# A change to a kernel

A Trainium2 kernel in raw Bass. Each change is traced through the code before it is run; then its result is given, and at the end why.

## The inputs

From the reference program:

~~~python
D_MODEL = 1024
BATCH = 1
SEQ = 256
DEPTH = 2
DEC_BATCH = 8
DEC_SEQ = 1
PAST_LEN = 2048
PAGE_SIZE = 128
MIX_DIM = 2 * D_MODEL
RWKV_DIM = MIX_DIM // 2
RWKV_HEAD = 64
RWKV_HEADS = RWKV_DIM // RWKV_HEAD
DECAY_LORA = 64
AAA_LORA = 64
GATE_LORA = 160
RWKV_PROJ = 3 * RWKV_DIM + DECAY_LORA + AAA_LORA + GATE_LORA
RWKV_GN_EPS = 64e-5
SC_DIM = MIX_DIM // 4
SC_WIDTH = 3
SC_PROJ = 3 * SC_DIM
SSM_DIM = MIX_DIM // 4
SSM_HEADDIM = 64
SSM_HEADS = SSM_DIM // SSM_HEADDIM
SSM_GROUPS = 2
SSM_STATE = 128
SSM_CONV = 4
SSM_CONV_DIM = SSM_DIM + 2 * SSM_GROUPS * SSM_STATE
SSM_PROJ = SSM_DIM + SSM_CONV_DIM + SSM_HEADS
SSD_CHUNK = 128
IN_COLS = RWKV_PROJ + SC_PROJ + SSM_PROJ
D_FF = 2816
NORM_EPS = 1e-6
kernel_name = 'hymba_rwkv7_shortconv_mamba2_macaron_step'
~~~

The reference program's inputs, by name, type and shape:

~~~text
x_prompt: float32 [1, 256, 1024]
x_sample: float32 [8, 1, 1024]
state_rwkv_shift: float32 [2, 8, 3360]
state_rwkv_wkv: float32 [2, 8, 16, 64, 64]
state_sc_buf: float32 [2, 8, 2, 512]
state_ssm_conv: float32 [2, 8, 3, 1024]
state_ssm: float32 [2, 8, 8, 64, 128]
norm_ffn1: float32 [2, 1024]
ffn1_w_in: float32 [2, 1024, 5632]
ffn1_w_out: float32 [2, 2816, 1024]
norm_mix: float32 [2, 1024]
w_in: float32 [2, 1024, 6440]
rwkv_mu: float32 [2, 3360]
rwkv_w0: float32 [2, 1024]
rwkv_w2: float32 [2, 64, 1024]
rwkv_a0: float32 [2, 1024]
rwkv_a2: float32 [2, 64, 1024]
rwkv_g2: float32 [2, 160, 1024]
rwkv_k_k: float32 [2, 1024]
rwkv_k_a: float32 [2, 1024]
rwkv_r_k: float32 [2, 16, 64]
rwkv_ln_w: float32 [2, 1024]
rwkv_ln_b: float32 [2, 1024]
sc_conv_w: float32 [2, 3, 512]
sc_norm: float32 [2, 512]
ssm_conv_w: float32 [2, 4, 1024]
ssm_conv_b: float32 [2, 1024]
ssm_dt_bias: float32 [2, 8]
ssm_A_log: float32 [2, 8]
ssm_D: float32 [2, 8]
ssm_norm: float32 [2, 512]
w_out: float32 [2, 2048, 1024]
norm_ffn2: float32 [2, 1024]
ffn2_w_in: float32 [2, 1024, 5632]
ffn2_w_out: float32 [2, 2816, 1024]
norm_final: float32 [1024]
~~~

## The kernel

This version passes the check below. Parts that the changes do not touch are left out, as marked.

~~~python
from contextlib import ExitStack
import numpy as np
import concourse.bass as bass
from concourse import mybir
F32 = mybir.dt.float32
F32R = mybir.dt.float32r
ALU = mybir.AluOpType
ACT = mybir.ActivationFunctionType
AX = mybir.AxisListType
P = 128
D = 1024
T = 256
NS = 8
N = T + NS
DEPTH = 2
KT = D // P
FF = 2816
FT = FF // P
HS = 64
RT = 8
RWKV_PROJ = 3 * D + 64 + 64 + 160
XT = 27
# ... lines 23 to 27 left out
MT = 2 * KT
# ... lines 29 to 63 left out
    at, where = 0, {}
# ... lines 65 to 73 left out
class Part:
    def __init__(self, program):
        self.program = program
        self.slot = next(program, None)
# ... lines 78 to 83 left out
class Stage:
    def __init__(self, nc, tag):
        self.nc, self.tag, self.ctx, self.sems, self.named = nc, tag, ExitStack(), [], {}
    def __enter__(self):
        return self
    def sem(self, name):
        s = self.ctx.enter_context(self.nc.semaphore(f"{self.tag}_{name}"))
        self.sems.append(s)
        return s
    def s(self, name):
        if name not in self.named:
            self.named[name] = self.sem(name)
        return self.named[name]
    def sb(self, name, shape, dt=F32):
        return self.ctx.enter_context(self.nc.sbuf_tensor(f"{self.tag}_{name}", shape, dt))
    def __exit__(self, *exc):
        if exc[0] is None:
            with self.nc.Block() as block:
                @block.gpsimd
                def _(pool):
                    numbers = sorted(s.num for s in self.sems)
                    starts = [n for n in numbers if n - 1 not in numbers]
                    ends = [n + 1 for n in numbers if n + 1 not in numbers]
                    for first, end in zip(starts, ends):
                        pool.sem_clear(range(first, end))
# ... lines 109 to 116 stand in the diff
            self.lo = [st.sb(f"lo{i}", [P, kp, P], F32R) for i in range(self.RING)]
        else:
            self.raw, self.hi, self.lo = buffers
        self.loaded = [st.sem(f"raw_loaded{i}") for i in range(raw_ring)]
        self.hi_ready = st.sem("hi_ready")
        self.lo_ready = [st.sem("lo_ready_pool"), st.sem("lo_ready_dve")]
        self.used = st.sem("half_used")
        self.on_dve = [n % 2 == 1 if on_dve is None else n in on_dve for n in range(len(halves))]
        self.last, self.landed, total = {}, [], [0] * raw_ring
# ... lines 126 to 150 stand in the diff
    def split_lo(self, eng, n):
        if n >= len(self.halves):
            return
        _, _, w, k = self.halves[n]
        eng.wait_ge(self.hi_ready, n + 1)
        eng.tensor_tensor(self.lo[n % self.RING][:, 0:k, 0:w], self._raw(n),
                          self.hi[n % self.RING][:, 0:k, 0:w].bitcast(F32), ALU.subtract).then_inc(self.lo_ready[self.on_dve[n]], 1)
    def product(self, pe, n, out, x_hi, x_lo, start=True, stop=True, ready=None, part=None):
        _, _, w, k = self.halves[n]
        pe.wait_ge(self.hi_ready, n + 1)
        pe.wait_ge(self.lo_ready[self.on_dve[n]], self.on_dve[:n + 1].count(self.on_dve[n]))
        hi, lo = self.hi[n % self.RING], self.lo[n % self.RING]
        part = range(k) if part is None else part
        for j in part:
            if ready is not None:
                ready(j)
            pe.matmul(out, hi[:, j, 0:w], x_hi[:, j], start=start and j == 0, stop=False)
            pe.matmul(out, hi[:, j, 0:w], x_lo[:, j], start=False, stop=False)
            mm = pe.matmul(out, lo[:, j, 0:w], x_hi[:, j], start=False, stop=stop and j == k - 1)
        if k - 1 in part:
            mm.then_inc(self.used, 1)
class Env:
    def const(self, name):
        at, n = CONST_WHERE[name]
# ... lines 175 to 177 left out
class Norm:
    def __init__(self, st, env, tag, gain, bank, h_hi, h_lo, rs, sq, rt, x_ready=None):
        self.env, self.gain, self.bank, self.x_ready = env, gain, bank, x_ready
        self.h_hi, self.h_lo, self.rs, self.sq, self.rt = h_hi, h_lo, rs, sq, rt
        sem = lambda name: st.sem(f"{tag}_{name}")
        self.hi_done, self.lo_done = sem("h_hi_done"), sem("h_lo_done")
        self.squared, self.folded, self.summed = sem("squared"), sem("squares_folded"), sem("mean_summed")
        self.rooted, self.inverted = sem("rooted"), sem("root_inverted")
    def act_hi(self, act, k):
        if self.x_ready is not None:
            act.wait_ge(self.x_ready, k + 1)
        act.activation(self.h_hi[:, k], self.env.x[:, k], ACT.Copy, scale=self.gain(k)).then_inc(self.hi_done, 1)
    def dve_lo(self, dve, k):
        dve.wait_ge(self.hi_done, k + 1)
        dve.scalar_tensor_tensor(out=self.h_lo[:, k], in0=self.env.x[:, k], scalar=self.gain(k), in1=self.h_hi[:, k].bitcast(F32),
                                 op0=ALU.mult, op1=ALU.subtract).then_inc(self.lo_done, 1)
    def act_square(self, act):
        if self.x_ready is not None:
            act.wait_ge(self.x_ready, KT)
        act.activation(self.sq[:], self.env.x[:], ACT.Square).then_inc(self.squared, 1)
    def dve_fold(self, dve):
        dve.wait_ge(self.squared, 1)
        for i, w in enumerate((4, 2, 1)):
            if i:
                dve.wait_ge(self.folded, i)
            dve.tensor_tensor(self.sq[:, 0:w], self.sq[:, 0:w], self.sq[:, w:2 * w], ALU.add).then_inc(self.folded, 1)
    def pe_mean(self, pe):
        pe.wait_ge(self.folded, 3)
        pe.matmul(self.env.ps[:, self.bank, 0:N], self.env.const("mean"), self.sq[:, 0], start=True, stop=True).then_inc(self.summed, 1)
    def act_root(self, act):
        act.wait_ge(self.summed, 1)
        act.activation(self.rt[:], self.env.ps[:, self.bank, 0:N], ACT.Sqrt, bias=self.env.eps[:, 0:1]).then_inc(self.rooted, 1)
    def dve_invert(self, dve):
        dve.wait_ge(self.rooted, 1)
        dve.reciprocal(self.rs[:], self.rt[:]).then_inc(self.inverted, 1)
    def pe_ready(self, pe):
        def ready(j):
# ... lines 215 to 220 stand in the diff
               ("gate_normed", [P, 2, N], F32), ("out_scaled", [P, 2, N], F32))
def ffn_pieces(w_in, w_out, layer, first_piece):
    wi = w_in[layer].rearrange("(k p) c -> p k c", p=P)
    wo = w_out[layer].rearrange("(k p) c -> p k c", p=P)
    pieces, halves = [], []
    for it in range(FT // 2):
        for part in range(2):
            c0 = part * FF + it * 2 * P
            pieces.append([((KT, 0, 2 * P), wi[:, :, c0:c0 + 2 * P])])
        for off in range(2):
            halves += [(first_piece + 2 * it, off * P, P, KT), (first_piece + 2 * it + 1, off * P, P, KT)]
    for c in range(KT // 2):
        for k0, kn in FFN_PARTS:
            halves += [(first_piece + len(pieces), off * P, P, kn) for off in range(2)]
# ... lines 235 to 243 stand in the diff
            self.buf[name] = place(f"{tag}_{name}", at, shape, dt)
            at += 4 * shape[1] * shape[2]
        sem = lambda name: st.sem(f"{tag}_{name}")
        self.gate_done, self.pr_done = sem("gate_normed_done"), sem("out_scaled_done")
        self.silu_done, self.hid_done = sem("silu_done"), sem("inner_done")
        self.ghi_done, self.glo_done, self.x_added = sem("hid_hi_done"), sem("hid_lo_done"), sem("x_added")
    def pool(self, pool):
        for n in range(self.base, self.base + FFN_OUT):
            if not self.ws.on_dve[n]:
                self.ws.split_lo(pool, n)
    def act(self, act):
        ws, base, buf = self.ws, self.base, self.buf
# ... lines 256 to 261 left out
        def hidden_hi(m):
            act.wait_ge(self.hid_done, m + 1)
            act.activation(g_hi[:, m], hid[:, m % 2], ACT.Copy).then_inc(self.ghi_done, 1)
# ... lines 265 to 280 left out
    def dve(self, dve):
        ws, base, buf, env, rs = self.ws, self.base, self.buf, self.env, self.norm.rs
        sg, hid, gn, pr, g_hi, g_lo = (buf[k] for k in ("silu_gate", "inner", "gate_normed", "out_scaled", "hid_hi", "hid_lo"))
        dve.wait_ge(self.norm.inverted, 1)
        def gate(m):
            dve.wait_ge(ws.used, base + 2 * m + 1)
# ... lines 287 to 296 left out
        def hidden_lo(m):
            dve.wait_ge(self.ghi_done, m + 1)
            dve.tensor_tensor(g_lo[:, m], hid[:, m % 2], g_hi[:, m].bitcast(F32), ALU.subtract).then_inc(self.glo_done, 1)
# ... lines 300 to 308 left out
        for mt in range(KT):
# ... lines 310 to 313 left out
            dve.wait_ge(ws.used, n + 1)
            if mt >= 2:
                dve.wait_ge(self.x_added, mt - 1)
            dve.tensor_tensor(pr[:, mt % 2], env.ps[:, mt % 4, 0:N], rs[:], ALU.mult).then_inc(self.pr_done, 1)
            dve.wait_ge(self.pr_done, mt + 1)
            dve.scalar_tensor_tensor(out=env.x[:, mt], in0=pr[:, mt % 2], scalar=0.5, in1=env.x[:, mt],
                                     op0=ALU.mult, op1=ALU.add).then_inc(self.x_added, 1)
# ... lines 321 to 324 left out
            if self.following is not None and mt % 2 == 0 and mt:
                self.following.dve_lo(dve, mt - 2)
                self.following.dve_lo(dve, mt - 1)
        if self.following is not None:
            self.following.dve_lo(dve, KT - 2)
            self.following.dve_lo(dve, KT - 1)
    def pe(self, pe):
        ws, base, env, norm = self.ws, self.base, self.env, self.norm
        g_hi, g_lo = self.buf["hid_hi"], self.buf["hid_lo"]
        for n in range(FFN_IN):
            m = n // 2
            if m >= 2:
# ... lines 337 to 343 stand in the diff
                self.side.pe(pe)
        for n in range(FFN_IN, FFN_OUT):
            i = n - FFN_IN
            c, part, off = i // 6, i // 2 % 3, i % 2
            mt, (k0, kn) = 2 * c + off, FFN_PARTS[i // 2 % 3]
            if part == 0:
                if mt >= 4:
                    pe.wait_ge(self.x_added, mt - 3)
# ... lines 352 to 357 left out
class Vectors:
    def __init__(self, st, env, layer, d, place, at):
        self.env = env
        sem = lambda name: st.sem(f"vec_{name}")
        self.rows = place("vector_rows", at, [P, 2, P])
        self.shift = place("shift_rows", at + 1024, [NS, XT * P])
        self.scb = place("sc_rows", at + 14848, [2 * NS, SC])
        self.conv = place("conv_rows", at + 16896, [3 * NS, D])
        self.zeroed, self.landed = sem("rows_zeroed"), sem("rows_landed")
        self.turned, self.copied, self.derived, self.a_done = sem("rows_turned"), sem("cols_copied"), sem("cols_derived"), sem("ssm_a_done")
        loads = []
        for which, group in ((0, ROWS_A), (1, ROWS_B)):
            for name, n in group:
                src = d[name][layer]
                row = COL[name] - which * P
                if name in ("rwkv_r_k", "sc_conv_w", "ssm_conv_w"):
                    src = src.rearrange("a b -> (a b)")
                full = n if name != "rwkv_mu" else n - 1
                loads.append((self.rows[row:row + full, which, :], src[0:full * P].rearrange("(r f) -> r f", f=P)))
                if full < n:
                    loads.append((self.rows[row + full:row + n, which, 0:RWKV_PROJ - full * P],
                                  src[full * P:RWKV_PROJ].rearrange("(r f) -> r f", r=1)))
        loads.append((self.shift[:, 0:RWKV_PROJ], d["state_rwkv_shift"][layer]))
        loads.append((self.scb[:], d["state_sc_buf"][layer].rearrange("b j f -> (b j) f")))
        loads.append((self.conv[:], d["state_ssm_conv"][layer].rearrange("b j f -> (b j) f")))
        for i, name in enumerate(("ssm_dt_bias", "ssm_A_log", "ssm_D")):
            loads.append((env.heads[:, i:i + 1], d[name][layer].rearrange("(h o) -> h o", o=1)))
        self.loads = loads
# ... lines 386 to 388 left out
    def sp(self, sp):
        sp.wait_ge(self.zeroed, 2)
        for dst, src in self.loads:
            sp.dma_start(dst, src).then_inc(self.landed, 16)
    def act(self, act):
        act.wait_ge(self.landed, 16 * len(self.loads))
        act.activation(self.env.heads[:, 3:4], self.env.heads[:, 1:2], ACT.Exp).then_inc(self.a_done, 1)
    def pe(self, pe):
        env, ps = self.env, self.env.ps
        ident = env.const("ident")
        nb = sum(n for _, n in ROWS_B)
        pe.wait_ge(self.landed, 16 * len(self.loads))
# ... lines 401 to 410 left out
        mm.then_inc(self.turned, 1)
    def dve(self, dve):
        env, ps = self.env, self.env.ps
        nb = sum(n for _, n in ROWS_B)
        dve.wait_ge(self.turned, 1)
        dve.tensor_copy(env.cols[:, 0:P + nb], ps[:, 4, 0:P + nb]).then_inc(self.copied, 1)
        dve.tensor_copy(env.shift[:], ps[:, 5, 0:XT * NS].rearrange("p (m b) -> p m b", b=NS)).then_inc(self.copied, 1)
        dve.tensor_copy(env.scb[:], ps[:, 4, 256:320].rearrange("p (m j) -> p m j", m=ST)).then_inc(self.copied, 1)
        dve.tensor_copy(env.conv[:], ps[:, 5, 256:448].rearrange("p (m j) -> p m j", m=8)).then_inc(self.copied, 1)
        dve.tensor_copy(env.dcol[:], ps[:, 4, 384:388]).then_inc(self.copied, 1)
        dve.wait_ge(self.copied, 5)
        dve.tensor_scalar(env.omu[:], env.col("rwkv_mu", 0, XT), -1.0, 1.0, ALU.mult, ALU.add).then_inc(self.derived, 1)
        dve.tensor_scalar(env.oka[:], env.col("rwkv_k_a", 0, RT), -1.0, 1.0, ALU.mult, ALU.add).then_inc(self.derived, 1)
        mu = env.col("rwkv_mu", 0, XT).unsqueeze(2).to_broadcast([P, XT, NS])
# ... lines 425 to 428 left out
def load_stage(nc, env, d):
    with Stage(nc, "load") as st:
        xp = st.sb("x_rows", [P, 2, D])
        xs = st.sb("x_sample_rows", [NS, D])
# ... lines 433 to 439 stand in the diff
                sp.dma_start(env.cst[:], d["cst"]).then_inc(cst_in, 16)
                sp.dma_start(xp[:], d["x_prompt"][0].rearrange("(a p) f -> p a f", p=P)).then_inc(rows_in, 16)
# ... lines 442 to 447 stand in the diff
                    pool.memset(env.eps[:, i:i + 1], v).then_inc(eps_set, 1)
            @block.tensor
            def _(pe):
                pe.wait_ge(cst_in, 16)
                pe.wait_ge(gains_in, 32)
                n = (DEPTH + 1) * KT
# ... lines 454 to 470 stand in the diff
        gain = env.gains[:, DEPTH * KT:]
        yp, ys = st.sb("y_rows", [P, 2, D]), st.sb("y_sample_rows", [NS, D])
        squared, summed, rooted = st.sem("squared"), st.sem("summed"), st.sem("rooted")
        ready, scaled = st.sem("rs_ready"), st.sem("y_scaled")
        turned, copied, stored = st.sem("y_turned"), st.sem("y_copied"), st.sem("y_stored")
        ps = env.ps
        with nc.Block() as block:
            @block.sync
            def _(sp):
                sp.wait_ge(copied, KT)
                sp.dma_start(d["y_prompt"][0].rearrange("(a p) f -> p a f", p=P), yp[:]).then_inc(stored, 16)
                sp.dma_start(d["y_sample"].rearrange("b a f -> (b a) f"), ys[:]).then_inc(stored, 16)
                sp.wait_ge(stored, 32)
            @block.scalar
            def _(act):
                act.activation(sq[:], env.x[:], ACT.Square).then_inc(squared, 1)
                act.wait_ge(summed, 1)
                act.activation(rt[:], ps[:, 6, 0:N], ACT.Sqrt, bias=env.eps[:, 0:1]).then_inc(rooted, 1)
            @block.tensor
            def _(pe):
                ident = env.const("ident")
                pe.wait_ge(squared, 1)
                for k in range(KT):
                    mm = pe.matmul(ps[:, 6, 0:N], env.const("mean"), sq[:, k], start=k == 0, stop=k == KT - 1)
                mm.then_inc(summed, 1)
                for k in range(KT):
                    pe.wait_ge(scaled, k + 1)
                    if k >= 2:
                        pe.wait_ge(copied, k - 1)
                    b = 3 * (k % 2)
                    for a in range(2):
                        pe.transpose(ps[:, b + a, 0:P], sq[:, k, a * P:(a + 1) * P], ident)
                    pe.transpose(ps[0:NS, b + 2, 0:P], sq[:, k, T:N], ident).then_inc(turned, 1)
            @block.vector
            def _(dve):
                dve.wait_ge(rooted, 1)
                dve.reciprocal(rs[:], rt[:]).then_inc(ready, 1)
                dve.wait_ge(ready, 1)
                for k in range(KT):
                    dve.scalar_tensor_tensor(out=sq[:, k], in0=env.x[:, k], scalar=gain[:, k:k + 1], in1=rs[:],
                                             op0=ALU.mult, op1=ALU.mult).then_inc(scaled, 1)
                for k in range(KT):
                    dve.wait_ge(turned, k + 1)
                    b = 3 * (k % 2)
                    dve.tensor_copy(yp[:, :, k * P:(k + 1) * P], ps[:, b:b + 2, 0:P])
                    dve.tensor_copy(ys[:, k * P:(k + 1) * P], ps[0:NS, b + 2, 0:P]).then_inc(copied, 1)
def conv_prompt(dve, s, dst, src, taps, width, done, first=0):
# ... lines 518 to 538 left out
ZONE = 78688
def front_stage(nc, env, mix, layer, d):
    with Stage(nc, f"front{layer}") as st:
        s, ps, at = st.s, env.ps, mix.place
# ... lines 543 to 545 left out
        A, B, CB, DB, EB = 3, 4, 5, 6, 7
        wi = d["w_in"][layer].rearrange("(k p) c -> p k c", p=P)
        SC0, Z0 = RWKV_PROJ, RWKV_PROJ + SC_PROJ
        X0 = Z0 + 512
        pieces, halves = ffn_pieces(d["ffn1_w_in"], d["ffn1_w_out"], layer, 0)
        base, ffn_count = len(halves), len(pieces)
        halves, tiles = halves + [(ffn_count, 0, 40, KT)], [("tail", 26)]
        pieces.append([((KT, 0, 32), wi[:, :, RWKV_PROJ - 32:RWKV_PROJ]), ((KT, 32, 8), wi[:, :, IN_COLS - 8:IN_COLS])])
        for kind, c0, first, count in (("xbc", X0, 0, 8), ("rwkv", 24 * P, 24, 2), ("z", Z0, 0, 4), ("x", SC0 + 1024, 0, 4),
                                       ("c", SC0 + 512, 0, 4), ("b", SC0, 0, 4), ("rwkv", 8 * P, 8, 8), ("rwkv", 0, 0, 8),
                                       ("rwkv", 16 * P, 16, 8)):
            for i in range(0, count, 2):
                halves += [(len(pieces), off * P, P, KT) for off in range(2)]
# ... lines 559 to 565 stand in the diff
        dt, dv, da = at("dt", 4096, [8, N]), at("dt_abs", 5152, [8, N]), at("dt_a", 6208, [8, N])
        cum, one_row = at("cum", 7264, [8, T]), at("one_row", 8320, [8, T])
        ctmp = at("c_gate", 9376, [P, 2, N])
# ... lines 569 to 584 left out
        sq, ym, acc, ctap = xa[:, 4:8], mix.ys[:, 4:8], mix.ys[:, 0:4], scn
# ... lines 586 to 588 left out
        nrm = at("kk_norm", 20736, [P, RT, N])
        fac, rk = at("key_factor", 63104, [P, 2, N]), at("r_k", 65216, [P, 2, N])
        lnb = at("ln_bias", 67328, [P, 1])
# ... lines 592 to 602 stand in the diff
        hs_in = d["state_ssm"][layer].rearrange("b (m h) p n -> m (h p) b n", h=2)
        hs_out = d["s_ssm"][layer].rearrange("b (m h) p n -> m (h p) b n", h=2)
        with nc.Block() as block:
            @block.sync
            def _(sp):
                def side(sp):
                    yield 4
                    sp.wait_ge(ffn.x_added, KT)
                    for m in range(4):
                        sp.dma_start(hst[:, m], hs_in[m]).then_inc(s("state_in"), 16)
                    yield 31
                    for m in range(2):
                        sp.wait_ge(s("hst_done"), m + 1)
                        sp.dma_start(hs_out[m], hst[:, m]).then_inc(s("state_out"), 16)
                    sp.wait_ge(s("xde_done"), 2)
                    sp.wait_ge(s("hfin_ps"), 1)
                    sp.dma_start(wa2[0:64, :], d["rwkv_w2"][layer]).then_inc(s("lora_in"), 16)
                    sp.dma_start(wa2[64:P, :], d["rwkv_a2"][layer]).then_inc(s("lora_in"), 16)
                    sp.dma_start(g2[:], d["rwkv_g2"][layer][0:P]).then_inc(s("lora_in"), 16)
                    sp.dma_start(g2b[:], d["rwkv_g2"][layer][P:160]).then_inc(s("lora_in"), 16)
                    yield 35
# ... lines 624 to 634 stand in the diff
                sp.wait_ge(s("state_out"), 64)
                sp.wait_ge(s("hfin_stored"), 16)
                sp.wait_ge(s("rows_stored"), 64)
            @block.gpsimd
            def _(pool):
                vec.pool(pool)
                pool.memset(prev[:, :, 0:1], 0.0).then_inc(zeroed, 1)
                pool.memset(mix.xs[:, XT - 1], 0.0).then_inc(zeroed, 1)
                pool.memset(last[:, XT - 1], 0.0).then_inc(zeroed, 1)
                ffn.pool(pool)
                ws.split_lo(pool, base)
                ws.split_lo(pool, base + 2)
                pool.wait_ge(ffn.x_added, KT)
# ... lines 648 to 650 left out
                def side(pool):
# ... lines 652 to 677 left out
            def _(act):
# ... lines 679 to 692 left out
                def side(act):
# ... lines 694 to 743 left out
                    for m in range(4):
# ... lines 745 to 749 left out
                        for b in range(NS):
                            act.activation(outer[:, b], ps[:, B + b // 4, (b % 4) * P:(b % 4 + 1) * P], ACT.Copy,
                                           scale=xs_dt[:, m, b:b + 1]).then_inc(s("outer_in"), 1)
# ... lines 753 to 767 left out
                    act.activation(sc_rows[:], ps[0:18, A, :], ACT.Copy).then_inc(s("rows_done"), 1)
                    for a in range(2):
                        act.activation(cv_rows[:, a * 512:(a + 1) * 512], ps[0:27, DB + a, :], ACT.Copy).then_inc(s("rows_done"), 1)
# ... lines 771 to 780 left out
                    for p in range(RT):
                        yield 40 + p
                        if p == 4:
# ... lines 784 to 786 left out
                            act.activation(nrm[:], nrm[:], ACT.Ln, scale=LN_SCALE).then_inc(s("norm_ln"), 1)
# ... lines 788 to 790 left out
                            act.activation(nrm[:], nrm[:], ACT.Exp, scale=-0.5, bias=lnb[:, 0:1]).then_inc(s("norm_inv"), 1)
                            act.activation(sc_root[:], sc_root[:], ACT.Exp, scale=-0.5).then_inc(s("norm_inv"), 1)
                            act.activation(root[:], root[:], ACT.Exp, scale=-0.5).then_inc(s("norm_inv"), 1)
                        gates(p)
                    yield 48
                    act.wait_ge(s("cum_sum"), RT)
                    act.wait_ge(s("lora_ps"), 3 * RT)
# ... lines 798 to 805 stand in the diff
                ws.split_hi(act, 2)
                ws.split_hi(act, 3)
                norm1.act_root(act)
                ffn.act(act)
                norm2.act_square(act)
                norm2.act_root(act)
                act.wait_ge(zeroed, 6)
                more = Part(side(act))
                for n, (kind, m) in enumerate(tiles):
                    more.go(n)
                    ws.split_hi(act, base + n + 4)
                    if kind in ("rwkv", "tail"):
                        q, w = order.index(m), P if kind == "rwkv" else 32
                        act.wait_ge(evicted, n + 1)
                        act.activation(mix.xs[0:w, m], prev[0:w, q % 2, 1:1 + N], ACT.Copy,
                                       scale=env.omu[0:w, m:m + 1]).then_inc(kept, 1)
                        act.activation(last[0:w, m], prev[0:w, q % 2, T:T + 9], ACT.Copy).then_inc(last_in, 1)
                more.finish()
            @block.vector
            def _(dve):
# ... lines 826 to 837 left out
                def evict(n, kind, m):
                    bank = ps[:, n % 3, 0:N]
                    dve.wait_ge(ws.used, base + n + 1)
# ... lines 841 to 872 left out
                def side(dve):
# ... lines 874 to 909 left out
                    for j in range(4):
                        yield 14 + 2 * j
                        for h in (2 * j, 2 * j + 1):
                            c0 = (h % 2) * T
# ... lines 914 to 1026 left out
                    for slot in range(40, 52):
# ... lines 1028 to 1047 left out
                        if slot == 47:
                            normed_keys(1)
                        if slot == 48:
# ... lines 1051 to 1054 left out
                        if slot == 49:
                            minus_b(1)
                        if slot == 50:
# ... lines 1058 to 1068 stand in the diff
                norm2.dve_fold(dve)
                norm2.dve_invert(dve)
                dve.wait_ge(norm2.inverted, 1)
                dve.wait_ge(zeroed, 6)
                dve.wait_ge(vec.derived, 4)
                more = Part(side(dve))
# ... lines 1075 to 1089 left out
            def _(pe):
# ... lines 1091 to 1096 left out
                def side(pe):
# ... lines 1098 to 1197 left out
                    for slot in range(39, 51):
                        yield slot
                        if slot < 47:
# ... lines 1201 to 1207 left out
                            pe.matmul(ps[:, A, 0:N], wa2[0:64, c], mix.xs[0:64, 24], start=True, stop=True).then_inc(s("lora_ps"), 1)
                            pe.matmul(ps[:, DB, 0:N], wa2[64:P, c], mix.xs[64:P, 24], start=True, stop=True).then_inc(s("lora_ps"), 1)
                            pe.matmul(ps[:, EB, 0:N], g2[:, c], mix.xs[:, 25], start=True, stop=False)
                            pe.matmul(ps[:, EB, 0:N], g2b[:, c], mix.xs[0:32, 26], start=False, stop=True).then_inc(s("lora_ps"), 1)
# ... lines 1212 to 1229 left out
                for n in range(H):
                    if n >= 3:
                        pe.wait_ge(evicted, n - 2)
                    else:
                        pe.wait_ge(ffn.x_added, n + 5)
                    if n == 3:
                        pe.wait_ge(s("dt_in"), 1)
                    ws.product(pe, base + n, ps[0:halves[base + n][2], n % 3, 0:N], h_hi, h_lo,
                               ready=norm2.pe_ready(pe) if n == 0 else None)
                    if n == 1:
                        norm2.pe_mean(pe)
                    more.go(n)
                more.finish()
class Mix:
    pass
def mix_stages(nc, env, layer, d):
# ... lines 1246 to 1255 stand in the diff
        mix.y_hi, mix.y_lo = rounded("y_hi", xs_at, 16), rounded("y_lo", xs_at, 0)
        with ExitStack() as zone:
            base = aligned(nc.sbuf_base)
            zone.enter_context(nc.sbuf_tensor(f"zone_{layer}", [P, ZONE // 4], F32))
            def place(name, offset, shape, dt=F32):
                return nc.alloc_sbuf_tensor_at(f"{name}_{layer}", shape, dt, offset=base + offset)
            mix.place = place
            mix.kkn = place("kk_normed", 12288, [P, RT, N])
            mix.cum = place("cum_decay", 29184, [P, RT, NCH, C + 1])
            mix.sws = place("decay_gate_sample", 37504, [P, RT, NS])
            mix.nb = place("minus_b", 37760, [P, RT, N])
# ... lines 1267 to 1273 left out
def back_stage(nc, env, mix, layer, d):
    LV, V = len(LEVELS), 5
    KK, DEC, MB, KEY, REC = range(V)
    with Stage(nc, f"back{layer}") as st:
        s, ps, at = st.s, env.ps, mix.place
        base2 = (nc.sbuf_base + 31) // 32 * 32
        def over(name, offset, shape, dt=F32):
# ... lines 1281 to 1309 left out
        first, levels = env.const("first"), env.const("levels")
# ... lines 1311 to 1321 left out
        T1B, UB, GB, WB, EB = 0, 1, 3, 5, 6
        head, dev = env.const("head"), r
        w_out = d["w_out"][layer].rearrange("(k p) c -> p k c", p=P)
        pieces, halves = [], []
# ... lines 1326 to 1329 left out
        OUT_HALVES = len(halves)
        ffn_pcs, ffn_halves = ffn_pieces(d["ffn2_w_in"], d["ffn2_w_out"], layer, len(pieces))
        pieces, halves = pieces + ffn_pcs, halves + ffn_halves
        ws = Stream(st, KT, pieces, halves, raw_ring=3, buffers=(
# ... lines 1334 to 1338 left out
        short_hi, short_lo, y_hi, y_lo, rstd = mix.short_hi, mix.short_lo, mix.y_hi, mix.y_lo, v
        norm3 = Norm(st, env, "ffn2", lambda k: env.col("norm_ffn2", k), 7, over("ffn2_h_hi", 54912, [P, KT, N], F32R),
                     over("ffn2_h_lo", 63360, [P, KT, N], F32R), over("ffn2_rs", 71808, [P, N]),
# ... lines 1342 to 1348 stand in the diff
                row_mem = d["row_scratch"]
                sp.wait_ge(s("turned"), 2)
# ... lines 1351 to 1359 left out
                for m in range(RT):
# ... lines 1361 to 1364 left out
                    for n, used in ((KK, 1), (DEC, 3), (MB, 4), (KEY, 0), (REC, 7)):
                        if n == KEY:
                            sp.wait_ge(s("key_row_used"), m + 1)
                        else:
                            sp.wait_ge(s("step"), STEPS * m + used)
# ... lines 1370 to 1374 left out
                    if m + 2 < RT:
                        sp.wait_ge(s("stored"), 16 * (m + 1))
# ... lines 1377 to 1382 stand in the diff
                def weigh(p):
                    b4 = p % 4
# ... lines 1385 to 1409 left out
                def short_split_lo(q):
                    pool.wait_ge(s("short_hi"), q + 1)
                    c = slice(2 * q, 2 * q + 2)
                    pool.tensor_tensor(short_lo[:, c], mix.ys[:, c], short_hi[:, c].bitcast(F32), ALU.subtract).then_inc(s("short_lo"), 1)
# ... lines 1414 to 1447 left out
            def _(act):
# ... lines 1449 to 1476 left out
                def state_copy(p, c):
                    n = 4 * p + c
                    act.wait_ge(s("st_ps"), n + 1)
                    act.activation(state_at[:, c], ps[:, EB + c % 2, G0 + c // 2 * C:G0 + c // 2 * C + C], ACT.Copy,
                                   scale=cend[:, p, c:c + 1]).then_inc(s("st_in"), 1)
# ... lines 1482 to 1638 left out
            def _(dve):
# ... lines 1640 to 1778 left out
                    dve.tensor_tensor(env.x[:, mt], ps[:, OUT_BANK[mt], 0:N], env.x[:, mt], ALU.add).then_inc(s("x_added"), 1)
# ... lines 1780 to 1787 left out
            def _(pe):
                def turn(p, part):
                    pe.wait_ge(s("masked"), 2 * p + 1 + part)
                    src = [b_k(p)[:, 0], b_k(p)[:, 1]] if part == 0 else [v[:, p], a_r(p)[:, 0]]
# ... lines 1792 to 2034 left out
                def ready(j):
                    pe.wait_ge(s("y_hi"), j + 1)
                    pe.wait_ge(s("y_lo"), j + 1)
                for mt in range(KT):
                    ws.product(pe, KT + mt, ps[:, OUT_BANK[mt], 0:N], y_hi, y_lo, start=False, stop=True,
                               ready=ready if mt == 0 else None)
# ... lines 2041 to 2048 left out
def trunk(nc, d):
    with ExitStack() as ctx:
        def sb(name, shape, dt=F32):
            return ctx.enter_context(nc.sbuf_tensor(name, shape, dt))
        env = Env()
        env.cst = sb("cst", [P, sum(n for _, n in CONST_WHERE.values())])
        env.x = sb("x", [P, KT, N])
        env.eps = sb("eps", [P, 3])
        env.cols = sb("cols", [P, NCOLS])
        env.omu = sb("one_minus_mu", [P, XT])
        env.oka = sb("one_minus_ka", [P, RT])
        env.shift = sb("shift_state", [P, XT, NS])
        env.scb = sb("sc_state", [P, ST, 2 * NS])
        env.conv = sb("conv_state", [P, 8, 3 * NS])
        env.heads = sb("ssm_heads", [8, 5])
# ... lines 2064 to 2069 stand in the diff
            mix_stages(nc, env, layer, d)
        final_stage(nc, env, d)
def kernel(**inputs):
# ... lines 2073 to 2088 left out
~~~

## The check

Each version is built for the chip and then run in the instruction-level simulator with its race detector on. The run must end, and the outputs must be finite and agree with the reference within bounds. A version can fail by a data race, a semaphore race, a deadlock, NaN or inf, wrong values, a read of memory that it has not written, or a refusal by the build. The simulator fills memory that was never written with NaN and refuses most reads of bytes that still belong to an earlier tile.

## Change 1, to the kernel above

~~~diff
--- before.py
+++ after.py
@@ -109,8 +109,8 @@
         self.ctx.close()
 class Stream:
     RING = 4
-    def __init__(self, st, kp, pieces, halves, raw_ring=4, on_dve=None, buffers=None):
-        self.pieces, self.halves, self.raw_ring = pieces, halves, raw_ring
+    def __init__(self, st, kp, pieces, halves, raw_ring=4, on_dve=None, buffers=None, resident=()):
+        self.pieces, self.halves, self.raw_ring, self.resident = pieces, halves, raw_ring, resident
         if buffers is None:
             self.raw = [st.sb(f"raw{i}", [P, kp, 2 * P]) for i in range(raw_ring)]
             self.hi = [st.sb(f"hi{i}", [P, kp, P], F32R) for i in range(self.RING)]
@@ -126,25 +126,30 @@
         for n, h in enumerate(halves):
             self.last[h[0]] = n
         for p, dmas in enumerate(pieces):
-            total[p % raw_ring] += 16 * len(dmas)
-            self.landed.append(total[p % raw_ring])
+            slot = (p - len(resident)) % raw_ring
+            total[slot] += 16 * len(dmas) if p >= len(resident) else 0
+            self.landed.append(total[slot])
     def load(self, sp, p):
-        if p >= self.raw_ring:
+        if p >= self.raw_ring + len(self.resident):
             n = max(self.last[q] for q in range(p - self.raw_ring + 1)) + 1
             sp.wait_ge(self.hi_ready, n)
             for eng in range(2):
                 if self.on_dve[:n].count(eng):
                     sp.wait_ge(self.lo_ready[eng], self.on_dve[:n].count(eng))
+        slot = (p - len(self.resident)) % self.raw_ring
         for (k, c0, w), src in self.pieces[p]:
-            sp.dma_start(self.raw[p % self.raw_ring][:, 0:k, c0:c0 + w], src).then_inc(self.loaded[p % self.raw_ring], 16)
+            sp.dma_start(self.raw[slot][:, 0:k, c0:c0 + w], src).then_inc(self.loaded[slot], 16)
     def _raw(self, n):
         p, c0, w, k = self.halves[n]
-        return self.raw[p % self.raw_ring][:, 0:k, c0:c0 + w]
+        if p < len(self.resident):
+            return self.resident[p][:, 0:k, c0:c0 + w]
+        return self.raw[(p - len(self.resident)) % self.raw_ring][:, 0:k, c0:c0 + w]
     def split_hi(self, act, n):
         if n >= len(self.halves):
             return
         p, _, w, k = self.halves[n]
-        act.wait_ge(self.loaded[p % self.raw_ring], self.landed[p])
+        if p >= len(self.resident):
+            act.wait_ge(self.loaded[(p - len(self.resident)) % self.raw_ring], self.landed[p])
         if n >= self.RING:
             act.wait_ge(self.used, n - self.RING + 1)
         act.activation(self.hi[n % self.RING][:, 0:k, 0:w], self._raw(n), ACT.Copy).then_inc(self.hi_ready, 1)
@@ -215,6 +220,24 @@
             pe.wait_ge(self.hi_done, j + 1)
             pe.wait_ge(self.lo_done, j + 1)
         return ready
+class NextInput:
+    def __init__(self, st, env, layer, x_ready=None):
+        self.env, self.layer, self.x_ready = env, layer, x_ready
+        self.hi_done, self.lo_done, self.weights_in = st.sem("next_h_hi_done"), st.sem("next_h_lo_done"), st.sem("next_weights_in")
+    def gain(self, k):
+        return self.env.gains[:, self.layer * KT + k:self.layer * KT + k + 1]
+    def act_hi(self, act, k):
+        act.wait_ge(self.x_ready, k + 1)
+        act.activation(self.env.in_hi[:, k], self.env.x[:, k], ACT.Copy, scale=self.gain(k)).then_inc(self.hi_done, 1)
+    def dve_lo(self, dve, k):
+        dve.wait_ge(self.hi_done, k + 1)
+        dve.scalar_tensor_tensor(out=self.env.in_lo[:, k], in0=self.env.x[:, k], scalar=self.gain(k), in1=self.env.in_hi[:, k].bitcast(F32),
+                                 op0=ALU.mult, op1=ALU.subtract).then_inc(self.lo_done, 1)
+    def sp_weights(self, sp, w_in):
+        wi = w_in[self.layer].rearrange("(k p) c -> p k c", p=P)
+        for part in range(2):
+            sp.dma_start(self.env.first_raw[part][:], wi[:, :, part * FF:part * FF + 2 * P]).then_inc(self.weights_in, 16)
+        sp.wait_ge(self.weights_in, 32)
 FFN_PARTS = ((0, 8), (8, 7), (15, 7))
 FFN_IN, FFN_OUT = 2 * FT, 2 * FT + 3 * KT
 FFN_BUFFERS = (("hid_hi", [P, FT, N], F32R), ("hid_lo", [P, FT, N], F32R), ("silu_gate", [P, 2, N], F32), ("inner", [P, 2, N], F32),
@@ -235,9 +258,9 @@
             pieces.append([((kn, 0, 2 * P), wo[:, k0:k0 + kn, c * 2 * P:(c + 1) * 2 * P])])
     return pieces, halves
 class Ffn:
-    def __init__(self, st, env, tag, ws, base, norm, place, bank_free, following=None, side=None, mean_after=1):
+    def __init__(self, st, env, tag, ws, base, norm, place, bank_free, following=None, side=None, mean_after=1, h_made=False):
         self.env, self.ws, self.base, self.norm, self.bank_free = env, ws, base, norm, bank_free
-        self.following, self.side, self.mean_after = following, side, mean_after
+        self.following, self.side, self.mean_after, self.h_made = following, side, mean_after, h_made
         at = 0
         self.buf = {}
         for name, shape, dt in FFN_BUFFERS:
@@ -337,7 +360,7 @@
                 pe.wait_ge(self.hid_done, m - 1)
             elif self.bank_free is not None:
                 self.bank_free(pe, n)
-            ws.product(pe, base + n, env.ps[:, n % 4, 0:N], norm.h_hi, norm.h_lo, ready=norm.pe_ready(pe) if n == 0 else None)
+            ws.product(pe, base + n, env.ps[:, n % 4, 0:N], norm.h_hi, norm.h_lo, ready=norm.pe_ready(pe) if n == 0 and not self.h_made else None)
             if n == self.mean_after:
                 norm.pe_mean(pe)
             if self.side is not None and n == 18:
@@ -433,7 +456,8 @@
         cst_in, rows_in, turned = st.sem("cst_in"), st.sem("rows_in"), st.sem("x_turned")
         gains = st.sb("gain_rows", [(DEPTH + 1) * KT, P])
         gains_in, gains_turned = st.sem("gains_in"), st.sem("gains_turned")
-        eps_set, copied = st.sem("eps_set"), st.sem("x_copied")
+        eps_set, copied, gains_copied = st.sem("eps_set"), st.sem("x_copied"), st.sem("gains_copied")
+        first = NextInput(st, env, 0, x_ready=copied)
         with nc.Block() as block:
             @block.sync
             def _(sp):
@@ -442,6 +466,7 @@
                 sp.dma_start(xs[:], d["x_sample"].rearrange("b a f -> (b a) f")).then_inc(rows_in, 16)
                 sp.dma_start(gains[0:DEPTH * KT], d["norm_ffn1"].rearrange("l (r f) -> (l r) f", f=P)).then_inc(gains_in, 16)
                 sp.dma_start(gains[DEPTH * KT:], d["norm_final"].rearrange("(r f) -> r f", f=P)).then_inc(gains_in, 16)
+                first.sp_weights(sp, d["ffn1_w_in"])
             @block.gpsimd
             def _(pool):
                 for i, v in enumerate((NORM_EPS, GN_EPS, 1.0)):
@@ -454,17 +479,29 @@
                 pe.transpose(env.ps[:, KT - 1, N:N + n], gains[:], env.const("ident")[0:n, 0:n]).then_inc(gains_turned, 1)
                 pe.wait_ge(rows_in, 32)
                 for k in range(KT):
+                    if k == KT - 1:
+                        pe.wait_ge(gains_copied, 1)
                     for a in range(2):
                         pe.transpose(env.ps[:, k, a * P:(a + 1) * P], xp[:, a, k * P:(k + 1) * P], env.const("ident"))
                     pe.transpose(env.ps[:, k, T:N], xs[:, k * P:(k + 1) * P],
                                  env.const("ident")[0:NS, 0:NS]).then_inc(turned, 1)
+            @block.scalar
+            def _(act):
+                act.wait_ge(gains_copied, 1)
+                for k in range(KT):
+                    first.act_hi(act, k)
             @block.vector
             def _(dve):
-                for k in range(KT):
-                    dve.wait_ge(turned, k + 1)
-                    dve.tensor_copy(env.x[:, k], env.ps[:, k, 0:N]).then_inc(copied, 1)
                 dve.wait_ge(gains_turned, 1)
-                dve.tensor_copy(env.gains[:], env.ps[:, KT - 1, N:N + (DEPTH + 1) * KT]).then_inc(copied, 1)
+                dve.tensor_copy(env.gains[:], env.ps[:, KT - 1, N:N + (DEPTH + 1) * KT]).then_inc(gains_copied, 1)
+                for k in range(KT + 2):
+                    if k < KT:
+                        dve.wait_ge(turned, k + 1)
+                        dve.tensor_copy(env.x[:, k], env.ps[:, k, 0:N]).then_inc(copied, 1)
+                    if k >= 2:
+                        if k == 2:
+                            dve.wait_ge(gains_copied, 1)
+                        first.dve_lo(dve, k - 2)
 def final_stage(nc, env, d):
     with Stage(nc, "fin") as st:
         sq, rt, rs = st.sb("fin_sq", [P, KT, N]), st.sb("fin_root", [P, N]), st.sb("fin_rs", [P, N])
@@ -559,7 +596,7 @@
                 tiles += [(kind, first + i), (kind, first + i + 1)]
                 pieces.append([((KT, 0, 2 * P), wi[:, :, c0 + i * P:c0 + (i + 2) * P])])
         H = len(tiles)
-        ws = Stream(st, KT, pieces, halves, raw_ring=3, on_dve={0, *range(1, len(halves), 2),
+        ws = Stream(st, KT, pieces, halves, raw_ring=3, resident=env.first_raw, on_dve={0, *range(1, len(halves), 2),
                                                                     *range(base + 4, base + 14, 2), *range(base + 48, base + H, 2)})
         order = [m for kind, m in tiles if kind in ("rwkv", "tail")]
         xdt = at("xdt", 0, [P, 2, 8, HS])
@@ -592,11 +629,11 @@
         r, k, v = mix.xs[:, 0:8], mix.xs[:, 8:16], mix.xs[:, 16:24]
         h_hi, h_lo = st.sb("h_hi", [P, KT, N], F32R), st.sb("h_lo", [P, KT, N], F32R)
         rs = st.sb("norm_rs", [P, N])
-        norm1 = Norm(st, env, "ffn1", lambda k: env.gains[:, layer * KT + k:layer * KT + k + 1], EB, h_hi, h_lo,
+        norm1 = Norm(st, env, "ffn1", lambda k: env.gains[:, layer * KT + k:layer * KT + k + 1], EB, env.in_hi, env.in_lo,
                      at("ffn1_rs", 75904, [P, N]), at("ffn1_squares", 23232, [P, KT, N]), at("ffn1_root", 31680, [P, N]))
         vec = Vectors(st, env, layer, d, at, 54912)
         norm2 = Norm(st, env, "mix", lambda k: env.col("norm_mix", k), A, h_hi, h_lo, rs, xa, ctmp[:, 0])
-        ffn = Ffn(st, env, "ffn1", ws, 0, norm1, at, None, following=norm2, side=vec, mean_after=2)
+        ffn = Ffn(st, env, "ffn1", ws, 0, norm1, at, None, following=norm2, side=vec, mean_after=1, h_made=True)
         norm2.x_ready = ffn.x_added
         zeroed, evicted, kept, last_in = st.sem("zeroed"), st.sem("evicted"), st.sem("kept"), st.sem("last_in")
         shifted, samples = st.sem("shifted"), st.sem("samples_shifted")
@@ -624,11 +661,11 @@
                     for m in range(2, 4):
                         sp.wait_ge(s("hst_done"), m + 1)
                         sp.dma_start(hs_out[m], hst[:, m]).then_inc(s("state_out"), 16)
-                for p in range(3):
+                for p in range(2, 5):
                     ws.load(sp, p)
                 vec.sp(sp)
                 more = Part(side(sp))
-                for p in range(3, len(pieces)):
+                for p in range(5, len(pieces)):
                     ws.load(sp, p)
                     more.go(2 * (p - ffn_count) - 9)
                 more.finish()
@@ -798,8 +835,6 @@
                     for i, sign in enumerate((-DECAY, DECAY)):
                         act.activation(mix.pq0[:, i], mix.cum[:, 0], ACT.Exp, scale=sign).then_inc(s("first_pq"), 1)
                     act.activation(mix.vecs[:, :, 1], mix.sws[:], ACT.Exp, scale=-DECAY).then_inc(s("vecs"), 1)
-                for k1 in range(KT):
-                    norm1.act_hi(act, k1)
                 ws.split_hi(act, 0)
                 ws.split_hi(act, 1)
                 norm1.act_square(act)
@@ -1058,11 +1093,9 @@
                             for m in range(4):
                                 dve.scalar_tensor_tensor(out=ym[:, m], in0=ym[:, m], scalar=env.col("ssm_norm", m), in1=root[:, m // 2],
                                                          op0=ALU.mult, op1=ALU.mult).then_inc(s("ssm_scaled"), 1)
-                for k1 in range(KT):
-                    norm1.dve_lo(dve, k1)
                 ws.split_lo(dve, 0)
+                ws.split_lo(dve, 1)
                 norm1.dve_fold(dve)
-                ws.split_lo(dve, 1)
                 ws.split_lo(dve, 3)
                 norm1.dve_invert(dve)
                 ffn.dve(dve)
@@ -1246,10 +1279,7 @@
     mix = Mix()
     with ExitStack() as ctx:
         aligned = lambda a: (a + 31) // 32 * 32
-        xs_at = aligned(nc.sbuf_base)
-        mix.xs = ctx.enter_context(nc.sbuf_tensor(f"xs_{layer}", [P, XT, N], F32))
-        ys_at = aligned(nc.sbuf_base)
-        mix.ys = ctx.enter_context(nc.sbuf_tensor(f"y_short_{layer}", [P, MT - RT, N], F32))
+        xs_at, ys_at, mix.xs, mix.ys = env.xs_at, env.ys_at, env.xs, env.ys
         def rounded(name, address, first):
             return nc.alloc_sbuf_tensor_at(f"{name}_{layer}", [P, RT, N], F32R, offset=address + 4 * N * first)
         mix.short_hi, mix.short_lo = rounded("short_hi", xs_at, 8), rounded("short_lo", ys_at, 0)
@@ -1342,7 +1372,10 @@
                      over("ffn2_squares", 23232, [P, KT, N]), over("ffn2_root", 31680, [P, N]), x_ready=s("x_added"))
         def out_bank_free(pe, n):
             pe.wait_ge(s("x_added"), (3, 4, 5, 1)[n])
-        ffn = Ffn(st, env, "ffn2", ws, OUT_HALVES, norm3, over, out_bank_free)
+        norm4 = NextInput(st, env, layer + 1) if layer + 1 < DEPTH else None
+        ffn = Ffn(st, env, "ffn2", ws, OUT_HALVES, norm3, over, out_bank_free, following=norm4)
+        if norm4 is not None:
+            norm4.x_ready = ffn.x_added
         with nc.Block() as block:
             @block.sync
             def _(sp):
@@ -1377,6 +1410,9 @@
                         sp.dma_start(state[:, m % 2], sin[m + 2]).then_inc(s(f"state{m % 2}_in"), 16)
                 for p in range(3, len(pieces)):
                     ws.load(sp, p)
+                if norm4 is not None:
+                    sp.wait_ge(ws.used, OUT_HALVES)
+                    norm4.sp_weights(sp, d["ffn1_w_in"])
                 sp.wait_ge(s("stored"), 16 * RT)
             @block.gpsimd
             def _(pool):
@@ -2064,6 +2100,13 @@
         env.dcol = sb("ssm_d", [P, 4])
         env.gains = sb("gains", [P, (DEPTH + 1) * KT])
         env.ps = ctx.enter_context(nc.psum_tensor("ps", [P, 8, 512], F32))
+        env.xs_at = (nc.sbuf_base + 31) // 32 * 32
+        env.xs = sb("xs", [P, XT, N])
+        env.ys_at = (nc.sbuf_base + 31) // 32 * 32
+        env.ys = sb("y_short", [P, MT - RT, N])
+        carried = lambda name, at, cols, dt: nc.alloc_sbuf_tensor_at(name, [P, KT, cols], dt, offset=at)
+        env.in_hi, env.in_lo = carried("in_h_hi", env.xs_at, N, F32R), carried("in_h_lo", env.xs_at + 4 * KT * N, N, F32R)
+        env.first_raw = [carried("first_raw0", env.xs_at + 8 * KT * N + 1056, 2 * P, F32), carried("first_raw1", env.ys_at, 2 * P, F32)]
         d["row_scratch"] = nc.dram_tensor("row_scratch", (5, 16, NS, HS), F32, kind="Internal").ap()
         load_stage(nc, env, d)
         for layer in range(DEPTH):
~~~

### Trace

1. The hunks in order.
- `Stream`: new `resident`; slots become `(p - len(resident)) % raw_ring`; `landed`, `load`, `_raw` and `split_hi` follow.
- `NextInput`: three semaphores; writes `env.in_hi`, `env.in_lo`, `env.first_raw`.
- `Ffn`: `h_made` drops the `ready` callback on product 0.
- `load_stage`: `gains_copied`, an ACT program, reordered DVE copies, two weight DMAs.
- `front_stage`: resident pieces 0 and 1, `norm1` on `env.in_hi/in_lo`, `mean_after` 2 to 1, SP loads from piece 2, hi/lo calls removed, DVE splits reordered.
- `mix_stages`: `xs` and `ys` come from `env`.
- `back_stage`: `norm4` as `following`; weight DMAs after `ws.used`.
- `trunk`: `xs`, `ys` and the aliases at fixed addresses.

2. Layout of the aliases. One `xs` block is 264*4 = 1056 bytes, so `xs` is 27*1056 = 28512. `in_hi` is bytes 0 to 8448 (blocks 0..7), `in_lo` 8448 to 16896 (blocks 8..15). `first_raw0` starts at 16896+1056 = 17952 (block 17) and takes 8*256*4 = 8192, ending at 26144, inside block 24. `first_raw1` takes 8192 of the 8448 bytes of `ys`. None of the four overlaps another. Both raw offsets are multiples of 32 from aligned bases. `xs` and `ys` were previously taken at the start of `mix_stages`; now they are taken after the same `env` tensors, so the peak there does not grow. `final_stage` now also holds 36960 bytes, beside about 22.8 KB of its own; no zone or ring is live there. That closes space.

3. Stream arithmetic with two residents and ring 3. For p=0 the slot is (-2)%3 = 1 and for p=1 it is 2; both add 0, since the conditional covers the whole right side. For p=2,3,4 the slots are 0,1,2 with landed 16 each; p=5 is slot 0, landed 32. SP starts with `range(2, 5)`. At p=5 the test `p >= 3 + 2` holds and `range(p - 3 + 1)` is 0..2, so it waits for the last half of piece 2, which held slot 0. At a later p the covered list ends at p-3, again the same slot. A piece of two DMAs, the tail, adds 32 to one slot; `split_hi` waits for the cumulative total. A later piece in that slot is issued only after `hi_ready` covers its predecessor, so counts cannot be borrowed. For the back stream `resident=()` reduces every formula to the old one. Closed.

4. Does the SP side program lose a slot? Trips p=3 and 4 formerly called `more.go(2 * (p - ffn_count) - 9)`. With `ffn_count` = 22+12 = 34 that is -71 and -69, below the first `yield 4`. At p=5 it is -67. Nothing was delivered there.

5. Load stage, PSUM and gains. PE turns the gains into bank 7, columns 264..287, and increments `gains_turned`. DVE waits for it, copies, and increments `gains_copied`. PE writes banks 0..6 meanwhile, and before k=7 does `pe.wait_ge(gains_copied, 1)`. Could this cycle? The DVE copy waits only for `gains_turned`, issued before any x transpose, so no. For x, DVE reads bank k after `turned` k+1 while PE is in bank k+1. There is no bank collision.

6. Load stage, DVE and ACT. ACT waits `gains_copied` 1, then for k waits `copied` k+1 and writes `in_hi[:, k]`. `copied` no longer counts the gains copy, so k+1 means exactly x blocks 0..k. DVE trips: k=0 and 1 copy only; k=2 copies x[2], waits `gains_copied`, then `dve_lo(0)` waits `hi_done` 1; k=9 does `dve_lo(7)`. Is the same-engine read of `env.x[:, 0]` covered? The Trainium skill's Vector page says the DRAIN does not make such a read safe. Here `hi_done` 1 follows ACT's wait on `copied` 1, which follows the DVE write, so a semaphore chain covers it. The gains read has its explicit wait. Neither last trip runs out of range.

7. Load stage, weights. Two DMAs each add 16 to `weights_in`; SP waits 32, the full total, so both have landed before its program ends. The columns `part * FF + 0..255` match pieces 0 and 1 of `ffn_pieces` at `it = 0`. The piece index order 0, 1 matches `first_raw[0]`, `first_raw[1]`.

8. Front start. Halves are (0,0), (1,0), (0,128), (1,128), so halves 0..3 are resident and need no `loaded` wait. Their bytes come from the previous stage. ACT: split_hi 0, 1, square, split_hi 2, 3, root. DVE: split_lo 0, 1, fold, split_lo 3, invert. Pool: half 2. PE: products 0, 1, mean, product 2. `split_lo(1)` needs `hi_ready` 2, which ACT gives before the square. Fold needs `squared`, the mean needs `folded` 3, root needs `summed`, invert needs `rooted`. PE reaches the mean after product 1, which needs DVE's two splits, both ahead of the fold. No cycle. The `lo_ready` counts for DVE still rise in order 0, 1, 3. The mean uses bank 7; products 0 and 1 use banks 0 and 1.

9. Removed calls. The removed `act_hi` and `dve_lo` fed `hi_done` and `lo_done` of `norm1`; their printed reader is `pe_ready`, skipped by `h_made=True`. `norm1.x_ready` is None, so the square does not wait. `squares` at 23232 and `root` at 31680 lie under `hid_lo` (23232 to 46464). `hidden_lo(0)` runs on DVE after `dve.wait_ge(self.norm.inverted, 1)`, which follows root and mean, so both reads are finished.

10. Is anything written over the carried bytes while the front still reads them? The early memset is `mix.xs[:, XT - 1]`, block 26, at 27456, beyond 26144. ACT's writes to `mix.xs[0:w, m]` follow `ffn.act` and `evicted`, hence all FFN products that read `in_hi/in_lo`. Block 24 overlaps the end of `first_raw0`; its readers, the splits of halves 0 and 2, fed products 0 and 2 and so precede `evicted`. `ys` is written by the mixer's side work; those writes are mostly left out, but its inputs come from evicted tiles. Lines 648 to 650 follow `ffn.x_added`.

11. Back stage, raw weights over live data. `y_hi` is blocks 16..23, `y_lo` blocks 0..7, `short_hi` blocks 8..15 and `short_lo` is `ys`. SP waits `ws.used` for `OUT_HALVES`. Products index `KT + mt`, so the last is 15 and `used` is 16 when it completes; the Trainium skill's TensorE page says matmuls complete in program order. PE itself waited for all `y_hi` and `y_lo`, so their writers are ordered too. `rstd = v` shares `y_hi`'s blocks and is overwritten by `y_hi` before that. The short products precede, since the y products use `start=False`. Any other back use of block 24 is in left-out lines.

12. Back stage, `in_hi/in_lo`. `following.act_hi` is in left-out lines of `Ffn.act`, but it waits `x_added` k+1, which comes after `ws.used` past the out-projection, so `y_lo` and `short_hi` are dead. `dve_lo` waits `hi_done`, and ACT's wait on `x_added` covers the x write. Is anything on `norm4` missing? The printed `Ffn` code calls only `dve_lo` on `following`; square and root are called by `front_stage` itself. `x_ready` is set before the Block. At layer 1, `norm4` is None and every use is guarded. Gains columns 8..15 serve layer 1.

13. Legality. `in_hi/in_lo` are F32R written by ACT Copy and by DVE, like the old `h_hi/h_lo`. `first_raw` is F32 in SBUF, as the rings are. The DMAs span 128 partitions with runs of 256 floats, and no engine sees an illegal memory.

14. Weighing. No fault was reached. The riskiest access is the back stage's weight DMA into blocks 17..24 and `ys`; it is closed by `sp.wait_ge(ws.used, OUT_HALVES)`. What remains is unseen use of those blocks in left-out back lines. The forecast is a pass.

Verdict before the run: it passes the check (chance of passing: 85 in 100).

### Result

The version passed the check. It also gave the right result on a Trainium2 chip.

## Why change 1 passed

A near version failed with a data race:

~~~text
PsumBankConflict: PSUM bank conflict (core 0): PE WRITE(ps) and the earlier DVE READ(ps) both use PSUM bank 7, partitions 0-31, and nothing orders them: the earlier instruction is DVE instruction #1 and engine PE is only synchronized with DVE instructions through #0.
Prior Instruction I-121 : DVE TensorCopy wait:S[load_gains_turned]>=1 out=[dt.float32@gains_set:[[24, 128], [1, 24]]] in=[dt.float32@ps_set+3848:[[4096, 128], [1, 24]]]  update:S[load_gains_copied]++1
[cut]
~~~

From that version to this one:

~~~diff
--- before.py
+++ after.py
@@ -480,4 +480,6 @@
                 pe.wait_ge(rows_in, 32)
                 for k in range(KT):
+                    if k == KT - 1:
+                        pe.wait_ge(gains_copied, 1)
                     for a in range(2):
                         pe.transpose(env.ps[:, k, a * P:(a + 1) * P], xp[:, a, k * P:(k + 1) * P], env.const("ident"))
~~~

The place most exposed is PSUM bank 7 in the load stage. The gains turn fills columns 264 to 287 of it (`N:N + n`), and the last x turn, k = 7, fills columns 0 to 263.

Before the change DVE copied the gains last, after `dve.wait_ge(turned, k + 1)` had reached 8. PE was therefore done with bank 7 when DVE read it. The change moves the gains copy first, so that ACT and DVE can scale x early, and that old order is gone.

The added `if k == KT - 1:` with `pe.wait_ge(gains_copied, 1)` restores an order. DVE's read completes before PE writes bank 7 again. It cannot cycle, because the copy waits only for `gains_turned`, which PE increments before any x turn.

The near version lacks only that wait. Its message names a PE write to `ps` and the DVE read at `ps_set+3848`, and 3848 = 7*512 + 264. The columns are disjoint, yet the message reports a conflict over bank 7, partitions 0-31. The Trainium skill's PSUM page gives the same rule: guard by bank and quadrant, not by address, since the chip raises an error instead of arbitrating.

The carried aliases hold as well: `sp.wait_ge(ws.used, OUT_HALVES)` precedes the weight DMAs into blocks 17 to 24 and `ys`.

The trace in hindsight. Step 5 decided the case: it named bank 7, columns 264 to 287, the wait before k = 7 and the absence of a cycle. The near version's message confirms that this wait is needed. 

Step 14 ranked the back stage's weight DMA as the riskiest access; the near run shows the bank 7 pair instead, which step 5 had closed.

Step 11 rested on left-out lines for the count of 16 behind `OUT_HALVES`, for where `v` lies, and for other back uses of block 24. Step 10 did so for the writes to `ys`, and step 12 for the call of `act_hi`. The pass settles that the checker finds no fault there; the chip run gave the right result.

To carry over. When a PSUM read is moved ahead of later TensorE writes, check every later write to the same bank and quadrant, disjoint columns included, for a wait on the moved read. The semaphore that once ordered the read after the writes no longer helps.
